# A change to a kernel

A Trainium2 kernel in raw Bass. Each change is traced through the code before it is run; then its result is given, and at the end why.

## The inputs

From the reference program:

~~~python
D_MODEL = 2048
BATCH = 1
SEQ = 256
DEPTH = 1
DEC_BATCH = 8
DEC_SEQ = 8
PAST_LEN = 2048
PAGE_SIZE = 128
CONV_W = D_MODEL // 4
NSA_W = D_MODEL // 2
MLSTM_W = D_MODEL // 4
MIX_W = CONV_W + NSA_W + MLSTM_W
CONV_K = 3
HEAD_DIM = 64
NSA_HEADS = NSA_W // HEAD_DIM
NSA_KV_HEADS = 4
NSA_GROUP = NSA_HEADS // NSA_KV_HEADS
CMP_STRIDE = 16
CMP_BLOCK = 2 * CMP_STRIDE
SEL_BLOCK = 64
SEL_TOPN = 16
WINDOW = 512
SEL_QBLOCK = 64
WIN_QBLOCK = 128
MLSTM_HEADS = 4
MLSTM_DH = MLSTM_W // MLSTM_HEADS
MLSTM_CHUNK = 64
PEER_HEADS = 8
PEER_NKEYS = 128
PEER_EXPERTS = PEER_NKEYS * PEER_NKEYS
PEER_DKEY = 256
PEER_TOPK = 16
PEER_TBLOCK = 128
RMS_EPS = 1e-6
MASK_BIG = 1e9
SPLIT_SIZES = (CONV_W, CONV_W, CONV_W, NSA_W, 6 * NSA_KV_HEADS * HEAD_DIM, 3 * NSA_HEADS,
               MLSTM_W, MLSTM_W, MLSTM_W, MLSTM_W, MLSTM_HEADS, MLSTM_HEADS)
IN_COLS = sum(SPLIT_SIZES)
kernel_name = 'hymba_conv_nsa_mlstm_peer_step'
~~~

The reference program's inputs, by name, type and shape:

~~~text
x_prompt: float32 [1, 256, 2048]
x_sample: float32 [8, 8, 2048]
cache_nsa_kv: float32 [1, 160, 128, 4, 4, 64]
state_win_kv: float32 [1, 8, 512, 2, 4, 64]
state_conv: float32 [1, 8, 2, 512]
state_mlstm_C: float32 [1, 8, 4, 128, 128]
state_mlstm_n: float32 [1, 8, 4, 128]
state_mlstm_m: float32 [1, 8, 4]
page_table: int32 [8, 16]
norm1_g: float32 [1, 2048]
w_in: float32 [1, 2048, 6200]
conv_w: float32 [1, 3, 512]
mlstm_gate_b: float32 [1, 2, 4]
mlstm_norm_g: float32 [1, 512]
w_out: float32 [1, 2048, 2048]
norm2_g: float32 [1, 2048]
peer_wq: float32 [1, 2048, 2048]
peer_subkeys: float32 [1, 8, 2, 128, 128]
peer_u: float32 [1, 16384, 2048]
peer_v: float32 [1, 16384, 2048]
final_norm_g: float32 [2048]
~~~

## The kernel

This version passes the check below. Parts that the changes do not touch are left out, as marked.

~~~python
from contextlib import ExitStack
import numpy as np
import concourse.bass as bass
from concourse import mybir
F32 = mybir.dt.float32
I32 = mybir.dt.int32
BF16 = mybir.dt.bfloat16
U32 = mybir.dt.uint32
ALU = mybir.AluOpType
ACT = mybir.ActivationFunctionType
AX = mybir.AxisListType.X
P = 128
D = 2048
SEQ, DEC_B, DEC_S = 256, 8, 8
# ... lines 15 to 33 left out
ZC = 6200
TILES = 3
ROWS = [128, 128, 64]
KT = D // P
# ... lines 38 to 41 left out
KS = KT // NSLOT
# ... lines 43 to 66 left out
    before = [slot[:p].count(b) for p, b in enumerate(slot)]
# ... lines 68 to 115 left out
def bc(ap, shape):
    return ap.to_broadcast(shape)
def hybrid_step(nc, at, ncol, const, x_prompt, x_sample, cache_nsa_kv, state_win_kv, state_conv, state_mlstm_C,
                state_mlstm_n, state_mlstm_m, page_table, norm1_g, w_in, conv_w, mlstm_gate_b, mlstm_norm_g,
                w_out, norm2_g, peer_wq, peer_subkeys, peer_u, peer_v, final_norm_g,
# ... lines 121 to 123 left out
    with ExitStack() as ctx:
        def sem(name):
            return ctx.enter_context(nc.semaphore(name))
# ... lines 127 to 132 left out
        R_X = R_PROD + D // 2
        R_XT = R_X + D
        R_Y = R_XT + D
        R_SKT = R_Y + D
        R_RING = R_SKT + D
        R_Z = R_RING + NSLOT * KS * WC
# ... lines 139 to 147 left out
        X, XT, Y = mem(R_X, D), mem3(R_XT, KT, P), mem(R_Y, D)
        QP = mem3(R_Y, 16, P)
        RING = mem(R_RING, NSLOT * KS * WC).rearrange("p (s k n) -> p s k n", s=NSLOT, k=KS)
        TAILW = mem3(R_RING, KT, TAIL)
        Z = [mem(R_Z, ZC), mem(R_Z + ZC, ZC), mem(R_Z, ZC)]
        G2B = [z[:, 0:D] for z in Z]
        XS, XTS = mem(R_Z + ZC, D), mem3(R_X + 1024, KT, 64)
# ... lines 155 to 160 left out
        ACC = [mem(R_ACC, D), mem(R_Z + ZC, D), X]
# ... lines 162 to 216 left out
            return arena[:, a:a + cols]
        def small3(a, b):
            return small(a * b).rearrange("p (a b) -> p a b", a=a)
        G1T, G2T, GB = small(KT), small(KT), small(8)
        ss, rstd = small(4), small(4)
        WAITED = small(1)
        GATE = small(48)
        PT_ROW = small(128).bitcast(I32)
        smx, ssum, srec = small(4), small(4), small(4)
        blk, blkw, blkb, top8 = small(33), small(33), small(33), small(8)
        pmx, psm, pfac = small3(2, 4), small3(2, 4), small3(2, 4)
        cmx, csm = small(16), small(16)
        ILOG, FLOG, BCUM, GLOG, MMAX, MT1, MT2, MLAST, MNEW, WL, SSQ, BM = (small3(TILES, MH) for _ in range(12))
        M0, M0B, DEN, EX, QN = small(MH), small(MH), small(2), small(2), small(8)
        DECD, DECB = small3(MH, DEC_B), small3(MH, DEC_B)
        NT, NO = small(32), small(36)
        EIDX, GG = small3(TILES, EXPERTS).bitcast(I32), small3(TILES, EXPERTS)
        DOTS = small(EXPERTS)
# ... lines 235 to 241 stand in the diff
        ld_xs, a_zs, st_z, ld_z = sem("sample_x_in"), sem("sample_z_staged"), sem("sample_z_stored"), sem("sample_z_in")
        st_kv, st_out = sem("new_kv_stored"), sem("outputs_stored")
        t_qk, v_qk = sem("qk_transposed"), sem("qkt_stored")
        pages_in, pv_in, win_in, vnew_in = sem("pages_in"), sem("page_values_in"), sem("window_in"), sem("new_values_in")
        v_qb, t_cmp, a_cmp, t_kt, a_kt = sem("qb_ready"), sem("cmp_kv_done"), sem("cmp_kv_stored"), sem("keys_transposed"), sem("keys_stored")
        t_wins, t_small, t_sel = sem("win_scores_done"), sem("cmp_new_scores_done"), sem("sel_scores_done")
        v_winm, v_cmpm, v_selm = sem("win_masked"), sem("cmp_max_ready"), sem("sel_masked")
        a_p, v_pc, t_imp = sem("sample_exp_done"), sem("cmp_probs_ready"), sem("importance_done")
        t_pt, a_pt, t_pv, v_or = sem("probs_transposed"), sem("probs_t_stored"), sem("values_done"), sem("branch_rows_ready")
        st_or, ld_os, a_gate = sem("branch_rows_stored"), sem("branch_rows_in"), sem("gate_exp_done")
        v_crep, t_pc, v_pck, t_pcs, v_pcm, a_pce = (sem("compress_repeated"), sem("pcmp_kv_done"), sem("pcmp_kv_stored"),
                                                    sem("pcmp_scores_done"), sem("pcmp_masked"), sem("pcmp_exp_done"))
        v_pcp, t_pct, v_pct, t_pcv, v_pcy = sem("pcmp_probs_ready"), sem("pcmp_transposed"), sem("pcmp_t_stored"), sem("pcmp_values_done"), sem("pcmp_y_ready")
        t_us, v_um, a_ue, t_ut, a_ut, t_uv, v_uy = (sem("unit_scores_done"), sem("unit_masked"), sem("unit_exp_done"),
                                                    sem("unit_transposed"), sem("unit_t_stored"), sem("unit_values_done"), sem("unit_y_ready"))
        v_u, st_u, ld_u, ld_cw, v_y = sem("conv_u_ready"), sem("conv_u_stored"), sem("shifted_u_in"), sem("conv_w_in"), sem("y_ready")
        ld_m, t_mt, a_mt, t_mn, v_mn = sem("mlstm_state_in"), sem("mlstm_qk_transposed"), sem("mlstm_qkt_stored"), sem("n_m_spread"), sem("n_m_stored")
        v_mf, a_mf, v_flog, t_bc = sem("gate_columns"), sem("gate_exp_ln_done"), sem("log_forget_ready"), sem("cumsum_done")
# ... lines 260 to 269 left out
        ld_g2, ld_gf, ld_sk, t_sk, v_sk, a_qp, t_sc, a_sc = (
            sem("norm2_g_in"), sem("final_g_in"), sem("subkeys_in"), sem("subkeys_transposed"), sem("subkeys_t_stored"),
            sem("peer_q_stored"), sem("key_scores_done"), sem("key_scores_stored"))
        v_cd, a_cd, v_route, v_acc0 = sem("candidates_shifted"), sem("gates_exp"), sem("routes_ready"), sem("peer_sum_starts")
# ... lines 274 to 286 left out
        rows = lambda t: slice(0, ROWS[t])
# ... lines 288 to 304 left out
        def sample_nsa(pe):
            ident, comp = k_("ident"), k_("compress")
            pe.sem_inc(t_pv, 7)
            with pe.Fori(0, DEC_B) as b:
# ... lines 309 to 352 left out
                def turn(n):
                    bank = 4 + n % 2
                    if n == 0:
                        last = nc.tensor.transpose(ps[:, bank, 0:128], PC, ident)
                    elif n == 1:
                        pe.wait_ge(a_p, b * 3 + 2)
                        for w in range(4):
                            last = nc.tensor.transpose(ps[:, bank, w * 128:w * 128 + 128], SW[:, w * 128:w * 128 + 128], ident)
                    elif n == 2:
                        pe.wait_ge(a_p, b * 3 + 3)
                        nc.tensor.transpose(ps[0:8, bank, 0:128], SW[:, 512:520], ident)
                        last = nc.tensor.transpose(ps[0:8, bank, 128:256], SS[:, 2048:2056], ident)
                    else:
                        for q in range(4):
                            o = (n - 3) * 512 + q * 128
                            last = nc.tensor.transpose(ps[:, bank, q * 128:q * 128 + 128], SS[:, o:o + 128], ident)
# ... lines 369 to 442 left out
                        last = nc.tensor.transpose(ps[:, 4 + kt, g * P:g * P + P], PP[:, n % 2, g, kt * P:kt * P + P], ident)
                    last.then_inc(t_ut, 1)
                fill()
                pe.wait_ge(a_ut, UT0[t] + (t + 1) * (n + 1))
                if n >= 2:
                    pe.wait_ge(v_uy, NU * t + n - 1)
                for g in range(GRP):
                    for kt in range(t + 1):
                        o = ZKV + 512 * br + 256 + kv * 64
                        last = nc.tensor.matmul(ps[:, 6 + n % 2, g * 64:g * 64 + 64], PPT[:, kt, g * P:g * P + P],
                                                Z[kt][:, o:o + 64], start=(kt == 0), stop=(kt == t))
                last.then_inc(t_uv, 1)
        @block.sync
        def _(sp):
            sp.dma_start(KONST, const).then_inc(ld_const, 16)
            sp.dma_start(GB, mlstm_gate_b.rearrange("a b h -> a (b h)").to_broadcast([P, 8])).then_inc(ld_small, 16)
            sp.dma_start(PT_ROW[0:1, :], page_table.rearrange("(a b) g -> a (b g)", a=1)).then_inc(ld_pt, 16)
            x_rows = [x_prompt[0, 0:P], x_prompt[0, P:SEQ], x_sample.rearrange("b s d -> (b s) d")]
            ext_rows = [conv_ext[0:258], conv_ext[0:258], conv_ext[258:338].rearrange("(b s) n -> b s n", s=10)]
            for t in range(TILES):
                r = rows(t)
                if t < 2:
                    if t:
                        sp.wait_ge(v_acc0, 1)
# ... lines 467 to 480 stand in the diff
                    sp.dma_start(TAILW, w_in[0].rearrange("(k p) n -> p k n", p=P)[:, :, NFULL * WC:]).then_inc(w_tail, 16)
                    if t == 0:
                        sp.dma_start(SK, peer_subkeys[0].rearrange("h c n d -> n (h c) d")).then_inc(ld_sk, 16)
                    sp.wait_ge(a_z, 13 * t + 17)
                else:
                    sp.wait_ge(v_c, MH)
                    sp.wait_ge(st_out, 16 * 7)
                    sp.wait_ge(st_z, 16 * 13)
                    sp.dma_start(Z[2][r], z_rows).then_inc(ld_z, 16)
                    sp.wait_ge(ld_z, 16)
                kv = Z[t][r, ZKV:ZKV + 1536]
                if t < 2:
                    q = slice(P * t, P * t + P)
                    sp.dma_start(p_rows[0, 0, q].rearrange("p a h d -> p (a h d)"), kv[:, 0:1024]).then_inc(st_out, 16)
                    sp.dma_start(p_win[0, 0, q].rearrange("p a h d -> p (a h d)"), kv[:, 1024:1536]).then_inc(st_out, 16)
                else:
                    sp.dma_start(new_kv, kv).then_inc(st_kv, 16)
                    sp.dma_start(s_rows[0].rearrange("b s a h d -> (b s) (a h d)"), kv[:, 0:1024]).then_inc(st_out, 16)
# ... lines 499 to 574 left out
                    sp.dma_start(p_m[0], MNEW[0:1, 1]).then_inc(st_out, 16)
                if t == 2:
                    sp.wait_ge(st_or, 48 * DEC_B + 48)
                    for n in range(3):
                        sp.dma_start(OS[n][0:64], branch_out[n].rearrange("b q h d -> (b q) (h d)")).then_inc(ld_os, 16)
                    sp.dma_start(MC[3], state_mlstm_C[0].rearrange("b h d e -> h d b e")[3]).then_inc(ld_mc, 16)
                    out_weights(4, 12)
                    for h in range(MH):
                        sp.wait_ge(v_c, MH + h + 1)
                        sp.dma_start(s_C[0].rearrange("b h d e -> h d b e")[h], MC[h]).then_inc(st_c, 16)
                    sp.wait_ge(v_no, 2)
                    sp.dma_start(s_n[0].rearrange("b h d -> (b h) d"), N32[0:32]).then_inc(st_out, 16)
                    for b in range(DEC_B):
                        sp.dma_start(s_m[0, b:b + 1], MNEW[8 * b:8 * b + 1, 2]).then_inc(st_out, 16)
                sp.wait_ge(v_y, t + 1)
                if t == 2:
                    sp.wait_ge(st_c, 16 * 2 * MH)
                sp.dma_start(X[r], x_rows[t]).then_inc(ld_xr, 16)
                sp.dma_start(G2B[t], norm2_g.to_broadcast([P, D])).then_inc(ld_g2, 16)
                for w, n0 in ((w_out, 0), (peer_wq, 16)):
                    for n in range(12 if w is w_out else 0, 16):
                        sp.wait_ge(w_used, W1[t] + n0 + n - 3)
                        part = w_part(w, n % 4, Y_ORDER[n // 4]) if w is w_out else w_part(w, n // 4, n % 4)
                        sp.dma_start(RING[:, n % 4], part).then_inc(w_slot[n % 4], 16)
                if t == 2:
                    sp.dma_start(s_win[0].rearrange("b w a h d -> b w (a h d)")[:, 0:WIN - 8],
                                 state_win_kv[0].rearrange("b w a h d -> b w (a h d)")[:, 8:WIN]).then_inc(st_out, 16)
                    sp.dma_start(s_win[0].rearrange("b w a h d -> b w (a h d)")[:, WIN - 8:WIN],
                                 new_kv.rearrange("(b s) n -> b s n", s=8)[:, :, 1024:1536]).then_inc(st_out, 16)
                if t == 1:
                    sp.wait_ge(v_x1, 8)
                    sp.dma_start(x1_rows[0], X).then_inc(st_x1, 16)
            sp.wait_ge(st_c, 16 * 2 * MH)
            sp.dma_start(ACC[1], x1_rows[0]).then_inc(ld_x1, 16)
            sp.dma_start(GFB, final_norm_g.rearrange("(a n) -> a n", a=1).to_broadcast([P, D])).then_inc(ld_gf, 16)
            for t in range(TILES):
                sp.wait_ge(v_out, t + 1)
                out = y_prompt[0, P * t:P * t + P] if t < 2 else y_sample.rearrange("b s d -> (b s) d")
                sp.dma_start(out, ACC[t][rows(t)]).then_inc(st_out, 16)
            sp.wait_ge(st_out, 16 * 23)
        @block.tensor
        def _(pe):
            ident, ones, comp = k_("ident"), k_("ones"), k_("compress")
            pe.wait_ge(ld_const, 16)
            def transposed(t, src, done, bank=0):
                r = ROWS[t]
                for j in range(4):
                    for q in range(4):
                        k = 4 * j + q
                        last = nc.tensor.transpose(ps[:, bank + j, q * P:q * P + r], src[0:r, k * P:(k + 1) * P], ident[0:r, 0:r])
                    last.then_inc(done, 1)
            stepped = [0]
            def row_step(bank=0):
                x = stepped[0]
                p = ON_PE[x]
                pe.wait_ge(g_in[SLOT[p]], 16 * BEFORE[p] + 16)
                pe.wait_ge(a_diag, x + 1)
                for j in range(4):
                    last = nc.tensor.matmul(ps[:, bank + j, :], DIAG[:, x % NDIAG], BUF[SLOT[p]][:, j * WC:j * WC + WC],
                                            start=(x in PE_AT), stop=(x + 1 in PE_AT))
                last.then_inc(p_used, 1)
                stepped[0] += 1
# ... lines 637 to 651 stand in the diff
                            pe.wait_ge(a_z, 13 * t + i + 1)
                            if t:
                                pe.wait_ge(a_zs, i + 1)
                        elif t == 0:
                            banks = (2 + i % 2,)
                            pe.wait_ge(a_z, 4 + max(i - 1, Z_FIRST))
                        else:
                            banks = (2, 3)
                            pe.wait_ge(a_z, 13 + 4 + i)
                            pe.wait_ge(a_zs, 4 + i)
                        if i < NFULL:
                            pe.wait_ge(w_slot[s], 4 * W0[t] + 16 * i + 16)
                        else:
                            pe.wait_ge(w_tail, 16 * t + 16)
                        for bank, lhs, m in zip(banks, (XT, XTS), (P, 64)[:t + 1]):
                            for k in range(KS * s, KS * s + KS) if i < NFULL else range(KT):
                                w, n = (RING[:, s, k - KS * s, :], WC) if i < NFULL else (TAILW[:, k, :], TAIL)
                                last = nc.tensor.matmul(ps[0:m, bank, 0:n], lhs[:, k, 0:m], w, start=(k == 0), stop=(k == KT - 1))
                        last.then_inc(w_used if i < NFULL else z_done, 1)
                    filled = [0]
                    def fill():
                        z_part(Z_FIRST + filled[0] // NSLOT, filled[0] % NSLOT)
                        filled[0] += 1
                    for i in range(Z_FIRST):
                        for s in range(NSLOT):
                            z_part(i, s)
# ... lines 678 to 683 stand in the diff
                    last = nc.tensor.transpose(ps[:, Q_BANKS[t][n // 4], (n % 4) * P:(n % 4) * P + r], z[0:r, o:o + P], ident[0:r, 0:r])
                    if n % 4 == 3:
                        last.then_inc(t_qk, 1)
                def mlstm_qk():
                    for n, o in ((0, ZMQ), (1, ZMK)):
                        for h in range(MH):
                            last = nc.tensor.transpose(ps[:, 6 + n, h * P:h * P + r], z[0:r, o + h * P:o + h * P + P], ident[0:r, 0:r])
                        last.then_inc(t_mt, 1)
                if t < 2:
                    fill()
                pe.wait_ge(v_qk, 9 * t + 9)
                if t == 2:
                    pe.wait_ge(v_flush, 1)
                    sample_nsa(pe)
                else:
                    prompt_nsa(pe, t, fill)
                    while filled[0] < NSLOT * (NFULL - Z_FIRST):
                        fill()
# ... lines 702 to 718 left out
                def out_part(n):
# ... lines 720 to 722 left out
                    for j in range(KS):
                        last = nc.tensor.matmul(ps[0:r, 4 + c, :], XT[:, KS * Y_ORDER[i] + j, 0:r], RING[:, c, j, :],
# ... lines 725 to 743 left out
                for h in range(MH):
                    hh = MH * t + h
                    vals = [Z[u][0:ROWS[u], ZMV + h * P:ZMV + h * P + P] for u in tiles]
# ... lines 747 to 824 left out
                def pair_scores(c):
                    pe.wait_ge(a_qp, 4 * t + c + 1)
                    if c >= 2:
                        pe.wait_ge(a_sc, 4 * t + c - 1)
# ... lines 829 to 831 left out
                def query_transposed(c):
                    pe.wait_ge(a_q2, c + 1)
                    if c >= 2:
                        pe.wait_ge(a_sc, 4 * t + c - 1)
# ... lines 836 to 838 left out
                if t == 2:
                    for c in range(4):
                        if c >= 2:
                            pe.wait_ge(a_q2, c - 1)
                        for s in range(NSLOT):
# ... lines 844 to 846 left out
                            for k in range(KS):
                                last = nc.tensor.matmul(ps[0:64, 4 + c % 2, :], XT[:, KS * s + k, 0:64], RING[:, s, k, :],
# ... lines 849 to 861 left out
                for c in range(4):
                    if c >= 2:
                        pe.wait_ge(a_qp, 4 * t + c - 1)
                    for s in range(NSLOT):
# ... lines 866 to 868 left out
                        for j in range(4):
                            for k in range(KS):
                                last = nc.tensor.matmul(ps[:, 4 + c % 2, j * P:j * P + r], RING[:, s, k, j * P:j * P + P], XT[:, KS * s + k, 0:r],
# ... lines 872 to 881 left out
        def _(act):
            act.sem_inc(a_z, 4)
            act.sem_inc(a_zs, 4)
            def gelu_exp(t):
                act.wait_ge(v_ge, t + 1)
                nc.scalar.activation(GE1[:, 0:COLS[t]], GE1[:, 0:COLS[t]], ACT.Exp, scale=-GELU_C).then_inc(a_ge, 1)
            def first_square(u):
                act.wait_ge(ld_x, 16 * u + 16) if u < 2 else act.wait_ge(ld_xs, 16)
                if u:
                    act.wait_ge(a_own, u + 1)
                nc.scalar.activation(XSQ[rows(u)], (X, X, XS)[u][rows(u)], ACT.Square, accum_out=ss[rows(u), N1[u]]).then_inc(a_own, 1)
            def first_root(u):
                act.wait_ge(v_rstd1, R1[u])
                nc.scalar.activation(rstd[rows(u), N1[u]], ss[rows(u), N1[u]], ACT.Sqrt).then_inc(a_own, 1)
            def first_scale(u):
                x = (X, X, XS)[u][rows(u)]
                act.wait_ge(v_rstd1, R2[u])
                nc.scalar.activation(x, x, ACT.Copy, scale=rstd[rows(u), N1[u]]).then_inc(a_xn, 1)
                act.wait_ge(a_xn, u + 1)
            diags = [0]
            def weight_diags(n):
                for x in range(diags[0], diags[0] + n):
# ... lines 904 to 906 left out
                    nc.scalar.activation(DIAG[:, x % NDIAG], k_("ident"), ACT.Copy, scale=GG[:, 0, c:c + 1]).then_inc(a_diag, 1)
                diags[0] += n
            for t in range(TILES):
                m, r, z = ROWS[t], rows(t), Z[t]
                if t == 0:
                    first_square(0)
                    first_root(0)
                    first_scale(0)
                def z_out(i):
# ... lines 916 to 920 left out
                    if t:
                        if i:
                            act.wait_ge(st_z, 16 * i)
                        nc.scalar.copy(STAGE[rows(2), 0:w], ps[rows(2), banks[1], 0:w]).then_inc(a_zs, 1)
                        act.wait_ge(a_zs, i + 5)
                        act.dma_start(z_rows[:, o:o + w], STAGE[rows(2), 0:w]).then_inc(st_z, 16)
# ... lines 927 to 932 left out
                nc.scalar.activation(GATE[r], z[r, ZG:ZG + 48], ACT.Exp, scale=-1.0).then_inc(a_gate, 1)
                def out_gate():
                    nc.scalar.activation(z[r, ZMO:ZMO + 512], z[r, ZMO:ZMO + 512], ACT.Exp, scale=-1.0).then_inc(a_sig, 1)
                def mlstm_qk():
                    if t == 1:
                        act.wait_ge(st_z, 16 * 13)
                    for bank, out in ((6, MQT[:, :, 0:m]), (7, MKT[:, :, P * (t % 2):P * (t % 2) + m])):
                        act.wait_ge(t_mt, 2 * t + 1 + bank // 7)
                        nc.scalar.copy(out, ps[:, bank].rearrange("p (h n) -> p h n", h=MH)[:, :, 0:m]).then_inc(a_mt, 1)
                if t < 2:
                    act.wait_ge(v_pcm, t + 1)
                    nc.scalar.activation(PCM, PCM, ACT.Exp, scale=SCALE).then_inc(a_pce, 1)
                    z_out(Z_FIRST)
                    def unit_exp(n):
                        act.wait_ge(v_um, NU * t + n + 1)
                        for g in range(GRP):
                            row = PP[:, n % 2, g, 0:(t + 1) * P]
                            nc.scalar.activation(row, row, ACT.Exp, bias=pmx[:, n % 2, g:g + 1], scale=SCALE,
# ... lines 951 to 968 left out
                else:
                    out_gate()
                    with act.Fori(0, DEC_B // 2) as bb:
                        for x in range(2):
# ... lines 973 to 977 left out
                            def keys(g):
# ... lines 979 to 983 left out
                                bank = (4, 2)[g % 2]
                                nc.scalar.copy((KTG, PTB)[g % 2], ps[:, bank:bank + 2, :]).then_inc(a_kt, 1)
# ... lines 986 to 997 left out
                            nc.scalar.activation(PC[:, 0:127], PC[:, 0:127], ACT.Exp, bias=smx[:, 0:1], scale=SCALE,
# ... lines 999 to 1001 left out
                            nc.scalar.activation(SW, SW, ACT.Exp, bias=smx[:, 2:3], scale=SCALE, accum_out=ssum[:, 2:3]).then_inc(a_p, 1)
# ... lines 1003 to 1007 left out
                            nc.scalar.activation(SS, SS, ACT.Exp, bias=smx[:, 1:2], scale=SCALE, accum_out=ssum[:, 1:2]).then_inc(a_p, 1)
# ... lines 1009 to 1012 left out
                def yt_stored(i):
                    j = Y_ORDER[i]
                    act.wait_ge(t_y, 4 * t + i + 1)
                    nc.scalar.copy(XT[:, 4 * j:4 * j + 4, 0:m], ps[:, y_bank(t, i)].rearrange("p (q n) -> p q n", q=4)[:, :, 0:m]).then_inc(a_yt, 1)
# ... lines 1017 to 1020 left out
                nc.scalar.activation(MT2[r, t], MT2[r, t], ACT.Exp, scale=-1.0).then_inc(a_mf, 1)
# ... lines 1022 to 1033 left out
                        yt_stored(1)
                if t == 1:
                    act.wait_ge(v_wl, 1)
                    nc.scalar.activation(WL[:, 0:2], WL[:, 0:2], ACT.Exp).then_inc(a_wl, 1)
                if t == 2:
                    act.wait_ge(v_wl, 3)
                    nc.scalar.activation(WL[r, 2], WL[r, 2], ACT.Exp).then_inc(a_wl, 1)
                    nc.scalar.activation(MT1[r, 2], MT1[r, 2], ACT.Exp).then_inc(a_wl, 1)
                act.wait_ge(v_ssq, t + 1)
                nc.scalar.activation(SSQ[r, t], SSQ[r, t], ACT.Sqrt).then_inc(a_ssq, 1)
                for i in range(2, 4):
                    yt_stored(i)
                act.wait_ge(v_x1, 4 * t + 4)
                nc.scalar.activation(Y[r], X[r], ACT.Square, accum_out=ss[r, 1:2]).then_inc(a_ss2, 1)
                act.wait_ge(v_ss2, 2 * t + 1)
                nc.scalar.activation(rstd[r, 1:2], ss[r, 1:2], ACT.Sqrt).then_inc(a_ss2, 1)
                act.wait_ge(v_ss2, 2 * t + 2)
                nc.scalar.activation(H[t][r], X[r], ACT.Copy, scale=rstd[r, 1:2]).then_inc(a_h, 1)
                for k in range(KT):
# ... lines 1053 to 1058 stand in the diff
                        act.wait_ge(v_route, 4 * t + c - 1)
                    nc.scalar.copy(SC[c % 2][r], ps[r, 6 + c % 2].rearrange("p (q n) -> p q n", q=4)).then_inc(a_sc, 1)
                for c in range(4):
                    act.wait_ge(w_used, W1[t] + 16 + 4 * c + 4)
                    if t == 2:
                        if c >= 2:
                            act.wait_ge(t_q2, c - 1)
                        nc.scalar.copy(QTOK[0:64, c % 2], ps[0:64, 4 + c % 2, :]).then_inc(a_q2, 1)
                        act.wait_ge(t_q2, c + 1)
                    bank = 6 + c % 2 if t == 2 else 4 + c % 2
                    nc.scalar.copy(QP[:, 4 * c:4 * c + 4, 0:m], ps[:, bank].rearrange("p (j n) -> p j n", j=4)[:, :, 0:m]).then_inc(a_qp, 1)
                    if t and c < 3:
                        weight_diags(PE_PLAN[c + 1])
                    elif t:
                        weight_diags(NDIAG)
                    if t == 2:
# ... lines 1075 to 1093 stand in the diff
            for t in range(TILES):
                r = rows(t)
                act.wait_ge(v_x2, t + 1)
                nc.scalar.activation(JUNK[t % 2][r], ACC[t][r], ACT.Square, accum_out=ss[r, t:t + 1]).then_inc(a_ss3, 1)
                act.wait_ge(v_ss3, t + 1)
                nc.scalar.activation(rstd[r, t:t + 1], ss[r, t:t + 1], ACT.Sqrt).then_inc(a_ss3, 1)
        @block.vector
        def _(dve):
            cnt = Counts(dve)
            taken = [0]
            def own(ins, plain=False):
                cnt.own(ins, v_own)
                if plain:
                    nc.vector.memset(WAITED, 0.0)
            def take(n):
                for p in ON_DVE[taken[0]:taken[0] + n]:
                    kind, t, c = ORDER[p]
                    rows_in = BUF[SLOT[p]]
                    dve.wait_ge(g_in[SLOT[p]], 16 * BEFORE[p] + 16)
                    if kind == "u":
                        nc.vector.tensor_tensor_reduce(out=PROD, in0=rows_in, in1=H[t], scale=1.0, scalar=0.0, op0=ALU.mult,
# ... lines 1115 to 1138 left out
            def add_tensor_sums(group, bank):
                dve.wait_ge(p_used, PE_AT[group + 1])
                for j in range(4):
                    a = ACC[0][:, j * WC:j * WC + WC]
                    own(nc.vector.tensor_tensor(a, a, ps[:, bank + j], ALU.add))
# ... lines 1144 to 1154 left out
            def first_mean(u):
                dve.wait_ge(a_own, R1[u])
                nc.vector.tensor_scalar(ss[rows(u), N1[u]], ss[rows(u), N1[u]], 1.0 / D, EPS, ALU.mult, ALU.add).then_inc(v_rstd1, 1)
            def first_rstd(u):
                dve.wait_ge(a_own, R2[u])
                nc.vector.reciprocal(rstd[rows(u), N1[u]], rstd[rows(u), N1[u]]).then_inc(v_rstd1, 1)
            def besides_head(t, h):
                r, z = rows(t), Z[t]
# ... lines 1163 to 1192 left out
            def route_pair(t, c):
                m, r, sets, hs = ROWS[t], rows(t), slice(4 * c, 4 * c + 4), slice(2 * c, 2 * c + 2)
# ... lines 1195 to 1199 left out
                own(nc.vector.tensor_tensor(CAND[r].rearrange("p h (i j) -> p h i j", i=TOPK), bc(tv(0).unsqueeze(3), [m, 2, TOPK, TOPK]),
                                            bc(tv(1).unsqueeze(2), [m, 2, TOPK, TOPK]), ALU.add))
# ... lines 1202 to 1206 left out
                for x, rank, num in ((0, FHI, E1), (1, FLO, E2)):
                    oh, ohf = OH[r].rearrange("p (h k i) -> p h k i", h=2, k=TOPK), OH[r].rearrange("p (x i) -> p x i", i=TOPK)
                    own(nc.vector.tensor_tensor(ohf, bc(k_("iota16")[r].unsqueeze(1), [m, 32, TOPK]),
                                                bc(flat(rank).unsqueeze(2), [m, 32, TOPK]), ALU.is_equal))
                    own(nc.vector.tensor_tensor(oh, oh, bc(ti(x).unsqueeze(2), [m, 2, TOPK, TOPK]), ALU.mult))
                    own(nc.vector.reduce_sum(flat(num), ohf, AX))
                if t < 2:
                    nc.vector.scalar_tensor_tensor(out=EIDX[r, t, 32 * c:32 * c + 32], in0=flat(E1), scalar=float(NKEY), in1=flat(E2),
                                                   op0=ALU.mult, op1=ALU.add).then_inc(v_route, 1)
                else:
                    for odd in range(2):
                        o = (64 * odd + 16 * c, 64 * odd + 16 * c + 16)
                        own(nc.vector.scalar_tensor_tensor(out=EIDX[r, 2, o[0]:o[1]], in0=E1[r, 2 * c + odd], scalar=float(NKEY),
                                                           in1=E2[r, 2 * c + odd], op0=ALU.mult, op1=ALU.add))
                    nc.vector.tensor_copy(EIDX[64:P, 2, 16 * c:16 * c + 16], EIDX[r, 2, o[0]:o[1]]).then_inc(v_route, 1)
                dve.wait_ge(v_route, 4 * t + c + 1)
            dve.wait_ge(ld_const, 16)
            own(nc.vector.memset(NO, 0.0))
            for t in range(TILES):
                m, r, z = ROWS[t], rows(t), Z[t]
                if t == 0:
# ... lines 1228 to 1239 stand in the diff
                        dve.wait_ge(w_used, W0[1] + max(i - 2, 0))
                        take(3 if i % 3 else 2)
                    paced_at[0] += n
                paced(NSLOT * Z_FIRST)
                if t == 2:
                    dve.wait_ge(st_x1, 16)
                qt = QTS if t == 2 else QT
                for bank in range(2):
                    dve.wait_ge(t_qk, 3 * t + bank + 1)
                    for e in range(2):
                        for x in range(2):
                            nc.vector.tensor_copy(qt[64 * e:64 * e + 64, 4 * bank:4 * bank + 4].rearrange("p (m x) n -> p x m n", x=2)[:, x, :, 0:m],
                                                  ps[64 * x:64 * x + 64, Q_BANKS[t][bank]].rearrange("p (e m n) -> p e m n", e=2, m=2)[:, e, :, 0:m]
                                                  ).then_inc(v_qk, 1)
                dve.wait_ge(t_qk, 3 * t + 3)
                if t < 2:
                    nc.vector.tensor_copy(mem3(R_TEMP + 1024, 4, SEQ)[:, :, P * t:P * t + P], ps[:, Q_BANKS[t][2]].rearrange("p (i n) -> p i n", i=4)).then_inc(v_qk, 1)
                else:
# ... lines 1258 to 1273 left out
                if t < 2:
                    paced()
                    for u in range(t + 1):
                        nc.vector.tensor_copy(CREP[:, u].rearrange("p (h c) -> p h c", c=16),
                                              bc(k_("compress")[:, 120 - 8 * u:136 - 8 * u].unsqueeze(1), [P, 8, 16])).then_inc(v_crep, 1)
                    dve.wait_ge(t_pc, t + 1)
                    nc.vector.tensor_copy(KC.rearrange("p a b -> p (a b)"), ps[:, 5, 0:32]).then_inc(v_pck, 1)
                    for o in range(2):
                        for v in range(2):
                            nc.vector.tensor_tensor(VBD[:, o, 256 * v:256 * v + 256].rearrange("p (g d) -> p g d", g=GRP),
                                                    bc(ps[:, 6, (2 * o + v) * 64:(2 * o + v) * 64 + 64].unsqueeze(1), [P, GRP, HD]),
                                                    bc(k_("headmask")[:, 4 * v:4 * v + 4].unsqueeze(2), [P, GRP, HD]), ALU.mult).then_inc(v_pck, 1)
# ... lines 1286 to 1288 left out
                    for e in range(2):
                        own(nc.vector.tensor_tensor(PCM.rearrange("p (k e g c) -> p e k g c", e=2, k=2, g=GRP)[:, e],
                                                    ps[:, 0 if e else 7, 0:128].rearrange("p (k g c) -> p k g c", k=2, g=GRP),
                                                    bc(k_("cmpneg%d" % t).unsqueeze(1).unsqueeze(1), [P, 2, GRP, 16]), ALU.add))
                    own(nc.vector.reduce_max(cmx, s3, AX))
                    nc.vector.tensor_tensor(s3, s3, bc(cmx.unsqueeze(2), [P, HEADS, 16]), ALU.subtract).then_inc(v_pcm, 1)
                    paced()
                    dve.wait_ge(a_pce, t + 1)
                    nc.vector.tensor_tensor(s3, s3, bc(k_("cmpone%d" % t).unsqueeze(1), [P, HEADS, 16]), ALU.mult).then_inc(v_pcp, 1)
# ... lines 1298 to 1306 left out
                    for o in range(2):
                        dve.wait_ge(t_pcv, 2 * t + o + 1)
                        nc.vector.tensor_tensor(Y[:, YB + o * 512:YB + o * 512 + 512].rearrange("p (h d) -> p h d", d=HD),
                                                ps[:, 6 + o].rearrange("p (h d) -> p h d", d=HD),
                                                bc(csm[:, 8 * o:8 * o + 8].unsqueeze(2), [P, 8, HD]), ALU.mult).then_inc(v_pcy, 1)
                    def unit_mask(n):
# ... lines 1313 to 1318 left out
                        own(nc.vector.tensor_tensor(PP[:, n % 2, :, t * P:t * P + P], src[:, :, t * P:t * P + P],
                                                    bc(k_("causal").unsqueeze(1), [P, GRP, P]), ALU.add))
# ... lines 1321 to 1325 left out
                    for n, (br, kv) in enumerate(UNITS):
# ... lines 1327 to 1333 left out
                        own(nc.vector.tensor_tensor(OTMP.rearrange("p (g d) -> p g d", g=GRP),
                                                    ps[:, 6 + n % 2, 0:256].rearrange("p (g d) -> p g d", g=GRP),
                                                    bc(pfac[:, n % 2].unsqueeze(2), [P, GRP, HD]), ALU.mult))
# ... lines 1337 to 1344 left out
                else:
# ... lines 1346 to 1349 left out
                    for b in range(DEC_B):
# ... lines 1351 to 1381 left out
                        for g in range(4):
                            dve.wait_ge(t_sel, 4 * b + g + 1)
                            own(nc.vector.tensor_tensor(SS[:, g * 512:g * 512 + 512].rearrange("p (n k) -> p n k", k=64),
                                                        ps[:, g].rearrange("p (n k) -> p n k", k=64),
                                                        bc(blkb[:, 8 * g:8 * g + 8].unsqueeze(2), [P, 8, 64]), ALU.add))
# ... lines 1387 to 1416 left out
                for h in range(MH):
# ... lines 1418 to 1445 left out
                    if t == 2:
                        bm = k_("batchmask")
                        own(nc.vector.tensor_tensor(QCM[r], ps[r, m_memory:m_memory + 2, :].rearrange("p j (b e) -> p (j b) e", e=DH),
                                                    bc(bm[r].unsqueeze(2), [m, DEC_B, DH]), ALU.mult))
# ... lines 1450 to 1460 left out
                    own(nc.vector.tensor_tensor_reduce(out=HN[r], in0=yh, in1=yh, scale=1.0, scalar=0.0, op0=ALU.mult, op1=ALU.add,
# ... lines 1462 to 1465 left out
                    if t == 2 and h == 0:
                        dve.wait_ge(ld_os, 48)
                        for n in range(3):
                            o = OS[n][r].rearrange("p (h d) -> p h d", d=HD)
                            own(nc.vector.tensor_tensor(o, o, bc(gate[:, n].unsqueeze(2), [m, HEADS, HD]), ALU.mult))
# ... lines 1471 to 1479 left out
                if t == 1:
                    nc.vector.tensor_tensor(WL[:, 0:2], GLOG[:, 0:2], bc(MLAST[:, 1:2], [P, 2, MH]), ALU.subtract).then_inc(v_wl, 1)
# ... lines 1482 to 1490 left out
                for h in range(MH if t else 0):
# ... lines 1492 to 1502 left out
                    else:
                        nc.vector.tensor_scalar(KW[r, 0], z[r, ZMK + h * DH:ZMK + h * DH + DH], WL[r, 2, h:h + 1], DH ** -0.5, ALU.mult, ALU.mult)
                        nc.vector.tensor_tensor(VB[r], bc(z[r, ZMV + h * DH:ZMV + h * DH + DH].unsqueeze(1), [m, DEC_B, DH]),
                                                bc(k_("batchmask")[r].unsqueeze(2), [m, DEC_B, DH]), ALU.mult).then_inc(v_kw, 1)
                        dve.wait_ge(ld_mc, 16 * MH)
                        own(nc.vector.tensor_tensor(MC[h], MC[h], bc(DECB[:, h].unsqueeze(2), [P, DEC_B, DH]), ALU.mult))
# ... lines 1509 to 1525 left out
                own(nc.vector.tensor_tensor(y, y, bc(SSQ[r, t].unsqueeze(2), [m, MH, DH]), ALU.mult))
                dve.sem_inc(v_y, 1)
                dve.wait_ge(ld_xr, 16 * t + 16)
                for c in range(4):
                    if t:
                        take(5)
                    dve.wait_ge(w_used, W1[t] + 12 + c + 1)
                    x = X[r, c * WC:c * WC + WC]
                    nc.vector.tensor_tensor(x, x, ps[r, 4 + c, :], ALU.add).then_inc(v_x1, 1)
                if t == 0:
                    for j in range(4):
                        dve.wait_ge(t_sk, j + 1)
                        nc.vector.tensor_copy(SKT[:, 4 * j:4 * j + 4], ps[:, j].rearrange("p (q n) -> p q n", q=4)).then_inc(v_sk, 1)
                dve.wait_ge(a_ss2, 2 * t + 1)
                nc.vector.tensor_scalar(ss[r, 1:2], ss[r, 1:2], 1.0 / D, EPS, ALU.mult, ALU.add).then_inc(v_ss2, 1)
                dve.wait_ge(a_ss2, 2 * t + 2)
                nc.vector.reciprocal(rstd[r, 1:2], rstd[r, 1:2]).then_inc(v_ss2, 1)
                dve.wait_ge(t_h, 4 * t + 4)
                dve.wait_ge(ld_g2, 16 * t + 16)
                own(nc.vector.tensor_tensor(H[t][r], H[t][r], G2B[t][r], ALU.mult))
# ... lines 1546 to 1551 stand in the diff
                    if t:
                        take(10 if c == 0 else 0)
                    if t == 2 and c == 0:
# ... lines 1555 to 1566 stand in the diff
                own(nc.vector.reduce_sum(GSUM[r], g, AX))
                own(nc.vector.reciprocal(GSUM[r], GSUM[r]))
                if t < 2:
                    own(nc.vector.tensor_tensor(g, g, bc(GSUM[r].unsqueeze(2), [m, PH, TOPK]), ALU.mult))
                else:
                    own(nc.vector.tensor_tensor(CVAL[r], g, bc(GSUM[r].unsqueeze(2), [m, PH, TOPK]), ALU.mult))
                    for odd in range(2):
                        own(nc.vector.tensor_copy(GG[64 * odd:64 * odd + 64, 2, 0:64].rearrange("p (c k) -> p c k", k=TOPK),
                                                  CVAL[r].rearrange("p (c x) k -> p x c k", x=2)[:, odd]))
                    own(nc.vector.memset(X[64:P], 0.0))
            def final_norm(t):
                x2, c, r = ACC[t][rows(t)], slice(t, t + 1), rows(t)
                dve.wait_ge(a_ss3, 2 * t + 1)
                nc.vector.tensor_scalar(ss[r, c], ss[r, c], 1.0 / D, EPS, ALU.mult, ALU.add).then_inc(v_ss3, 1)
                if t < 2:
                    take(2)
                dve.wait_ge(a_ss3, 2 * t + 2)
                own(nc.vector.reciprocal(rstd[r, c], rstd[r, c]))
                nc.vector.scalar_tensor_tensor(out=x2, in0=x2, scalar=rstd[r, c], in1=GFB[r], op0=ALU.mult, op1=ALU.mult).then_inc(v_out, 1)
# ... lines 1586 to 1599 left out
            own(nc.vector.tensor_copy(HALF[rows(2)], X[64:P]))
            nc.vector.tensor_tensor(X[rows(2)], X[rows(2)], HALF[rows(2)], ALU.add).then_inc(v_x2, 1)
            final_norm(2)
        @block.gpsimd
        def _(pool):
            tables = {"u": peer_u[0], "v": peer_v[0], "p": peer_v[0]}
            for p, (kind, t, c) in enumerate(ORDER):
# ... lines 1607 to 1609 left out
                if SLOT[p] >= NBUF and q is None:
                    pool.wait_ge(w_used, W1[2] + W_REST)
                if q is not None:
# ... lines 1613 to 1615 left out
_INS = ["x_prompt", "x_sample", "cache_nsa_kv", "state_win_kv", "state_conv", "state_mlstm_C", "state_mlstm_n",
        "state_mlstm_m", "page_table", "norm1_g", "w_in", "conv_w", "mlstm_gate_b", "mlstm_norm_g", "w_out", "norm2_g",
        "peer_wq", "peer_subkeys", "peer_u", "peer_v", "final_norm_g"]
# ... lines 1619 to 1640 left out
~~~

## The check

Each version is built for the chip and then run in the instruction-level simulator with its race detector on. The run must end, and the outputs must be finite and agree with the reference within bounds. A version can fail by a data race, a semaphore race, a deadlock, NaN or inf, wrong values, a read of memory that it has not written, or a refusal by the build. The simulator fills memory that was never written with NaN and refuses most reads of bytes that still belong to an earlier tile.

## Change 1, to the kernel above

~~~diff
--- before.py
+++ after.py
@@ -235,7 +235,7 @@
         ps = ctx.enter_context(nc.psum_tensor("ps", [P, 8, 512], F32))
         ld_const, ld_x, ld_small, ld_pt = sem("ld_const"), sem("x_in"), sem("ld_small"), sem("ld_page_table")
         v_own, a_own, a_xn = sem("vector_step_done"), sem("x_ss_or_root"), sem("x_scaled")
-        v_rstd1, t_x, v_xt = sem("rstd1_ready"), sem("x_transposed"), sem("xt_stored")
+        v_rstd1, t_x, v_xt, a_xt = sem("rstd1_ready"), sem("x_transposed"), sem("xt_stored"), sem("second_xt_stored")
         w_slot = [sem("w_slot%d_in" % s) for s in range(NSLOT)]
         w_used, w_tail = sem("w_slot_used"), sem("w_tail_in")
         z_done, a_z = sem("z_product_done"), sem("z_stored")
@@ -467,14 +467,13 @@
                     sp.dma_start(X[r], x_rows[t]).then_inc(ld_x, 16)
                     if t:
                         sp.dma_start(XS[rows(2)], x_rows[2]).then_inc(ld_xs, 16)
-                        sp.wait_ge(v_cd, 1)
                     else:
                         with nc.allow_non_contiguous_dma(reason="vectors laid along partitions"):
                             sp.dma_start(G1T, norm1_g[0].rearrange("(k p) -> p k", p=P)).then_inc(ld_small, 16)
                             sp.dma_start(G2T, norm2_g[0].rearrange("(k p) -> p k", p=P)).then_inc(ld_small, 16)
                     for i in range(NFULL):
                         for s in range(NSLOT):
-                            if i:
+                            if t or i:
                                 sp.wait_ge(w_used, W0[t] + i * NSLOT + s - 3)
                             sp.dma_start(RING[:, s], w_part(w_in, Z_ORDER[i], s)).then_inc(w_slot[s], 16)
                     sp.wait_ge(w_used, W0[t] + 4 * NFULL - 3)
@@ -637,15 +636,16 @@
             for t in range(TILES):
                 r = ROWS[t]
                 z = Z[t]
-                if t:
-                    pe.wait_ge(a_sc, 4 * t)
                 if t < 2:
                     pe.wait_ge(a_xn, t + 1)
                     transposed(t, X, t_x)
                     if t:
                         pe.wait_ge(a_xn, 3)
+                        pe.wait_ge(a_sc, 4)
                         transposed(2, XS, t_x, 4)
-                    pe.wait_ge(v_xt, (4, 12)[t])
+                        pe.wait_ge(a_xt, 32)
+                    else:
+                        pe.wait_ge(v_xt, 4)
                     def z_part(i, s):
                         if i < Z_FIRST:
                             banks = (4 + i % 4, i % 4)
@@ -678,6 +678,7 @@
                     fill()
                     pe.wait_ge(a_z, 13 * t + 4 + Z_FIRST)
                 else:
+                    pe.wait_ge(a_sc, 4 * t)
                     pe.wait_ge(ld_z, 16)
                 for n in range(12):
                     o = ZQ + P * n if n < 8 else ZKV + 512 * (1 + (n - 8) // 2) + P * (n % 2)
@@ -1053,6 +1054,13 @@
                     if k % 4 == 0:
                         act.wait_ge(t_h, 4 * t + k // 4 + 1)
                     nc.scalar.activation(XT[:, k, 0:m], ps[:, k // 4, (k % 4) * P:(k % 4) * P + m], ACT.Copy, scale=G2T[:, k:k + 1]).then_inc(a_ht, 1)
+                if t == 0:
+                    first_square(1)
+                    first_square(2)
+                    first_root(1)
+                    first_root(2)
+                    first_scale(1)
+                    first_scale(2)
                 def scores_out(c):
                     act.wait_ge(t_sc, 4 * t + c + 1)
                     if c >= 2:
@@ -1075,19 +1083,17 @@
                         scores_out(c)
                     elif c:
                         scores_out(c - 1)
-                    if t == 0 and c == 2:
-                        first_square(1)
-                        first_square(2)
-                if t == 0:
-                    first_root(1)
-                    first_root(2)
                 if t < 2:
                     scores_out(3)
                 if t:
                     weight_diags(PE_PLAN[4] - NDIAG)
                 if t == 0:
-                    first_scale(1)
-                    first_scale(2)
+                    for u, xt, bank in ((1, XT, 0), (2, XTS, 4)):
+                        n = ROWS[u]
+                        for k in range(KT):
+                            if k % 4 == 0:
+                                act.wait_ge(t_x, 4 * u + k // 4 + 1)
+                            nc.scalar.activation(xt[:, k, 0:n], ps[:, bank + k // 4, (k % 4) * P:(k % 4) * P + n], ACT.Copy, scale=G1T[:, k:k + 1]).then_inc(a_xt, 1)
                 act.wait_ge(v_cd, t + 1)
                 nc.scalar.activation(GG[r, t], GG[r, t], ACT.Exp).then_inc(a_cd, 1)
             gelu_exp(2)
@@ -1228,12 +1234,10 @@
                     first_mean(0)
                     first_rstd(0)
                     dve.wait_ge(ld_small, 48)
-                for u, xt, bank in ([(0, XT, 0)], [(1, XT, 0), (2, XTS, 4)], [])[t]:
-                    n = ROWS[u]
-                    for j in range(4):
-                        dve.wait_ge(t_x, 4 * u + j + 1)
-                        nc.vector.tensor_tensor(xt[:, 4 * j:4 * j + 4, 0:n], ps[:, bank + j].rearrange("p (q n) -> p q n", q=4)[:, :, 0:n],
-                                                bc(G1T[:, 4 * j:4 * j + 4].unsqueeze(2), [P, 4, n]), ALU.mult).then_inc(v_xt, 1)
+                for j in range(4 if t == 0 else 0):
+                    dve.wait_ge(t_x, j + 1)
+                    nc.vector.tensor_tensor(XT[:, 4 * j:4 * j + 4], ps[:, j].rearrange("p (q n) -> p q n", q=4),
+                                            bc(G1T[:, 4 * j:4 * j + 4].unsqueeze(2), [P, 4, P]), ALU.mult).then_inc(v_xt, 1)
                 paced_at = [0]
                 def paced(n=1):
                     for i in range(paced_at[0], paced_at[0] + n if t == 1 else 0):
@@ -1546,6 +1550,10 @@
                 if t == 0:
                     nc.vector.tensor_copy(ACC[0], X).then_inc(v_acc0, 1)
                     dve.wait_ge(v_acc0, 1)
+                    first_mean(1)
+                    first_mean(2)
+                    first_rstd(1)
+                    first_rstd(2)
                 if t == 2:
                     own(nc.vector.tensor_copy(H[2][64:P], H[2][r]))
                 for c in range(4):
@@ -1555,12 +1563,6 @@
                         dve.wait_ge(st_c, 16 * 2 * MH)
                     dve.wait_ge(a_sc, 4 * t + c + 1)
                     route_pair(t, c)
-                    if t == 0 and c == 1:
-                        first_mean(1)
-                        first_mean(2)
-                    if t == 0 and c == 2:
-                        first_rstd(1)
-                        first_rstd(2)
                 g = GG[r, t].rearrange("p (h k) -> p h k", h=PH)
                 nc.vector.tensor_tensor(g, CVAL[r], bc(CVAL[r, :, 0:1], [m, PH, TOPK]), ALU.subtract).then_inc(v_cd, 1)
                 dve.wait_ge(a_cd, t + 1)
~~~

### Trace

1. The hunks in order.
   - Semaphores: `a_xt` is added.
   - SP: the t = 1 wait `v_cd >= 1` goes, and the RING loads at i = 0 now wait on `w_used` for t = 1 too.
   - PE, tile head: the `a_sc` wait moves behind the X transposes (banks 0-3) and before the XS ones (banks 4-7). The t = 1 wait becomes `a_xt >= 32`. For t = 2 the `a_sc` wait goes to the else branch.
   - ACT, t = 0: both squares, roots and scales of u = 1, 2 move in front of the query loop (X, XS, XSQ, ss, rstd; `a_own`, `a_xn`).
   - ACT: the old places are removed, and 32 copies from PSUM to XT and XTS are added after `scores_out(3)`.
   - DVE: the XT/XTS multiplies of u = 1, 2 go. The means and reciprocals move behind `ACC[0] <- X`, before all routing.

2. Is the new `a_xt >= 32` reachable with the right data? For u = 1, k = 0..15, ACT waits `t_x` for 5, 6, 7, 8. For u = 2 it waits for 9..12. Each copy increments by 1, so 16 + 16 = 32. A column of G1T is a [128,1] scale on ACT, and PSUM is a legal ACT source. G1T was loaded for tile 0 (`ld_small, 48` is waited by DVE, whose results ACT has since consumed). Counts and operands agree.

3. Do the XTS writes clobber X before it is transposed? XTS starts at R_X + 1024, inside X. Its first write waits `t_x >= 9`, and PE issues all four X groups (`t_x` 5..8) earlier. The Trainium skill's TensorE page says matmuls start and complete in program order, so those reads of X are over. Closed.

4. Is XT still read by tile 0's query products when ACT writes it? The copies come after c = 3, where ACT waited `w_used >= W1[0] + 16 + 16`, all sixteen query parts. Closed. Banks 4-7 hold query and score results until ACT copies them. `pe.wait_ge(a_sc, 4)` stands before the XS transposes, and the query copies precede the score copies on ACT. Banks 0-3 last held the H transposes, which ACT read before `a_xn` reaches 2. The transposes have their banks free.

5. Do the shared counts keep their order? On ACT: square 0, root 0, square 1, square 2, root 1, root 2, giving `a_own` 1..6 as before. On DVE: mean 0, reciprocal 0, mean 1, mean 2, reciprocal 1, reciprocal 2, giving `v_rstd1` 1..6 as before. R1, R2 and N1 are left out, but the order of increments they index is unchanged.

6. Who supplies the input that the moved squares await? `first_square(1)` begins with `act.wait_ge(ld_x, 16 * u + 16)`, which is `ld_x >= 32`. The second increment of 16 comes from `sp.dma_start(X[r], x_rows[t]).then_inc(ld_x, 16)` in SP's t = 1 trip. That is issued after `sp.wait_ge(v_acc0, 1)` and after everything in SP's t = 0 trip. `v_acc0` needs DVE to finish tile 0's `ACC[0] <- X`, which stands before the moved means, so that wait can pass. The remaining question is whether SP can end its t = 0 trip while ACT stands at this square.

7. SP's last lines of t = 0 are the ring loads of `peer_wq`, n0 = 16, n = 0..15, each behind `sp.wait_ge(w_used, W1[t] + n0 + n - 3)`:
   - n = 0: W1[0] + 13, thirteen output parts used.
   - n = 3: W1[0] + 16, all output parts.
   - n = 4: W1[0] + 17, one query part.
   - n = 11: W1[0] + 24, eight query parts (c = 0 and c = 1).
   - n = 12: W1[0] + 25, a ninth query part, the first of c = 2.
   - n = 15: W1[0] + 28, all twelve parts of c = 0..2.

   The scale is confirmed on ACT: `act.wait_ge(w_used, W1[t] + 16 + 4 * c + 4)` marks chunk c complete at four parts per chunk.

8. Can PE produce the ninth query part? Its loop for t < 2 has `if c >= 2: pe.wait_ge(a_qp, 4 * t + c - 1)`. At t = 0, c = 2 that is `a_qp >= 1`. Chunks 0 and 1 use banks 4 and 5 with no such wait, so PE reaches at most W1[0] + 24 and then needs one query copy out of bank 4.

9. Who gives `a_qp` its first increment? Only `nc.scalar.copy(QP[:, 4 * c:4 * c + 4, 0:m], ...).then_inc(a_qp, 1)` in ACT's query loop at c = 0. After the change, the six calls `first_square(1)` ... `first_scale(2)` precede that loop in ACT's program. The Trainium skill's PSUM page calls ScalarE's queue strict FIFO, so the copy cannot pass the wait on `ld_x`.

10. The cycle with numbers: ACT waits `ld_x >= 32` while `ld_x` is 16. SP, which would issue that load, waits at n = 12 for `w_used >= W1[0] + 25` while it is at W1[0] + 24 at most. PE waits `a_qp >= 1` while it is 0, or earlier inside `pair_scores(0)`, whose first line is `pe.wait_ge(a_qp, 1)`. The increment lies behind ACT's wait. Does another path break it? The X load is printed in SP's t = 1 trip only, and `ld_x` must be 16 per tile for `first_square(0)` to mean tile 0. The lines left out of the query loop would have to produce parts before their own printed wait, which program order excludes.

11. Was the old placement free of it? The squares stood at c == 2 on ACT, after the copies of c = 0, 1, 2, so `a_qp` was 3. PE's c = 3 wait needs only 2, and `w_used` gets to W1[0] + 32. SP then passes n = 15 and issues the tile 1 load. That placement had a progress guarantee that the new one removes.

12. Other engines at the stall: DVE passes `v_acc0` and stops in `first_mean(1)`, waiting for a third `a_own` increment from the blocked square. No route is computed, so DVE opens nothing. Dropping `v_cd` on SP does not help, since SP never reaches t = 1. The XSQ address is left out, but its access lies behind the same wait.

13. The new XT and XTS copies are ordered and counted. The fault is the circular wait SP (`w_used`) -> PE (`a_qp`) -> ACT (`ld_x`) -> SP. It depends on no timing and is met in tile 0, before any new data access happens. The forecast is a hang with ACT at `first_square(1)`.

Verdict before the run: it deadlocks (chance of passing: 3 in 100).

### Result

The version deadlocked.

~~~text
DeadlockException: Deadlock detected!
simulate(): machine quiescent with 33 timeline(s) still parked — deadlock:
  core 0 I-10535: parked on SemWait { wait: SyncWait { sync_type: semaphore, id: 231, ant_name: Some("routes_ready"), wait_mode: sem_ge_imm, wait_value: Some(1), wait_reg: None }, receive_overhead_ns: 8 }
  core 0 I-221: parked on SemWait { wait: SyncWait { sync_type: semaphore, id: 115, ant_name: Some("w_slot_used"), wait_mode: sem_ge_imm, wait_value: Some(73), wait_reg: None }, receive_overhead_ns: 0 }
  core 0 I-2616: parked on SemWait { wait: SyncWait { sync_type: semaphore, id: 226, ant_name: Some("peer_q_stored"), wait_mode: sem_ge_imm, wait_value: Some(1), wait_reg: None }, receive_overhead_ns: 29 }
  core 0 I-5157: parked on SemWait { wait: SyncWait { sync_type: semaphore, id: 101, ant_name: Some("x_in"), wait_mode: sem_ge_imm, wait_value: Some(32), wait_reg: None }, receive_overhead_ns: 4 }
  core 0 I-6219: parked on SemWait { wait: SyncWait { sync_type: semaphore, id: 105, ant_name: Some("x_ss_or_root"), wait_mode: sem_ge_imm, wait_value: Some(3), wait_reg: None }, receive_overhead_ns: 7 }
[cut]
~~~

## Trying a fix

Step 10 found it: `x_in` at 32 is ACT's `first_square(1)`, `w_slot_used` at 73 is SP's n = 12 wait, and `peer_q_stored` at 1 is PE's. The repair must release all SP's query loads first; the printed `c == 2` place, after `scores_out(1)`, does.

~~~diff
--- before.py
+++ after.py
@@ -1055,11 +1055,4 @@
                         act.wait_ge(t_h, 4 * t + k // 4 + 1)
                     nc.scalar.activation(XT[:, k, 0:m], ps[:, k // 4, (k % 4) * P:(k % 4) * P + m], ACT.Copy, scale=G2T[:, k:k + 1]).then_inc(a_ht, 1)
-                if t == 0:
-                    first_square(1)
-                    first_square(2)
-                    first_root(1)
-                    first_root(2)
-                    first_scale(1)
-                    first_scale(2)
                 def scores_out(c):
                     act.wait_ge(t_sc, 4 * t + c + 1)
@@ -1084,4 +1077,11 @@
                     elif c:
                         scores_out(c - 1)
+                    if t == 0 and c == 2:
+                        first_square(1)
+                        first_square(2)
+                        first_root(1)
+                        first_root(2)
+                        first_scale(1)
+                        first_scale(2)
                 if t < 2:
                     scores_out(3)
~~~

At `c == 2` ACT has seen `w_used` reach W1[0] + 28, so SP passes n = 15 and loads X. DVE's means need only the squares and roots; scores 0 and 1 were stored without `v_route`, so routing may follow. The orders behind `a_own` and `v_rstd1` stay. The remaining risk is a left-out alias or a race in the new XT copies, hidden until now; a pass is likely. Chance of passing: 85 in 100.

The patched version passed the check.

The run confirms that the cycle is gone (the patched version was not run on a chip). The patch cures the fault but gives up part of the change: squares, roots and scales again follow the query copies of c = 0 to 2, and DVE's routing of tile 0 now waits for the squares and roots. The try's "DVE's means need only the squares and roots" is loose: the means need only the squares, the roots wait for the means, and the reciprocals wait for the roots. "The repair must release all SP's query loads first" is too strong: issuing the X and XS loads earlier in SP's t = 0 trip could serve too.

## Why change 1 failed

The rule comes from the code: each engine meets its own waits in program order, so no ACT instruction may await a load that SP can issue only after an increment standing behind that instruction. Before the change the squares stood after three `QP` copies, and those copies protected them. A chip would hang too, as the hang page of the Trainium skill says of unsatisfiable semaphore waits.

The trace in hindsight. The forecast was right, and by the true cause: steps 6 to 10 decide the case and hold. The result settles two doubts. SP got past n = 11, so `w_used` did reach W1[0] + 24 as step 8 said, although the PE lines that increment it there are left out. This reads the message's 73 as W1[0] + 25, so W1[0] as 48; the lines that set W1 are left out. DVE is parked on a third `a_own`, as step 12 said. Whether PE stands at its c = 2 wait or in `pair_scores(0)` stays open; both wait for `a_qp` 1. The pass of the patched version agrees with steps 2 to 5, which found the new copies ordered and counted.

To carry over. When a step is moved earlier on an in-order engine, find where the DMA that it awaits is issued, and check that the issuing queue can get there without an increment that now lies behind the moved step.
